# A change to a kernel

A Trainium2 kernel in raw Bass. Each change is traced through the code before it is run; then its result is given, and at the end why.

## The inputs

From the reference program:

~~~python
D_MODEL = 1024
BATCH = 1
SEQ = 512
DEPTH = 1
DEC_BATCH = 8
DEC_SEQ = 1
PAST_LEN = 4096
PAGE_SIZE = 128
D_MIX = D_MODEL
D_NSA = D_MIX // 2
D_CONV = D_MIX - D_NSA
HEAD_DIM = 64
N_HEADS = D_NSA // HEAD_DIM
N_KV = 2
GQ = N_HEADS // N_KV
CONV_W = 3
CMP_STRIDE = 16
CMP_RATIO = 2
CMP_LEN = CMP_STRIDE * CMP_RATIO
CMP_HIDDEN = 2 * HEAD_DIM
SLC_LEN = 64
N_SELECT = 16
WINDOW = 512
WIN_QBLOCK = 128
SLC_QBLOCK = 32
N_BUCKETS = 32
MAX_DISTANCE = 128
N_GROUPS = 4
N_EXP = 8
TOP_K = 2
D_FF = 256
ALPHA = (2 * DEPTH) ** 0.25
BETA = (8 * DEPTH) ** -0.25
NEG = -1e30
FORCE = 1e6
N_IN = D_NSA + 6 * N_KV * HEAD_DIM + 3 * N_HEADS + 3 * D_CONV
kernel_name = 'hymba_conv_nsa_hmoe_decode_step'
~~~

## The kernel

This version passes the check below. Parts that the changes do not touch are left out, as marked.

~~~python
from contextlib import ExitStack
import math
import numpy as np
import concourse.bass as bass
from concourse import mybir
F32 = mybir.dt.float32
I32 = mybir.dt.int32
U32 = mybir.dt.uint32
ACT = mybir.ActivationFunctionType
ALU = mybir.AluOpType
AX = mybir.AxisListType.X
ds = bass.ds
P = 128
D = 1024
KT = D // P
SEQ, DB = 512, 8
TOK = SEQ + DB
HALF = TOK // 2
QT = SEQ // P
TT = QT + 1
HD, NKV, GQ = 64, 2, 4
NH = NKV * GQ
DG = NH * HD
# ... lines 24 to 31 left out
NCMP = CHUNKS - 1
PCH = SEQ // STRIDE
PCMP = PCH - 1
# ... lines 35 to 40 left out
NEG = -1e30
# ... lines 42 to 48 left out
CAP = 96
# ... lines 50 to 52 left out
O_KV = DG
# ... lines 54 to 96 left out
    at, out = 0, {}
# ... lines 98 to 103 left out
class Own:
    def __init__(self, engine, sem):
        self.engine, self.sem, self.n, self.turn = engine, sem, 0, None
    def did(self, instruction):
        instruction.then_inc(self.sem, 1)
        self.n += 1
    def settle(self):
        self.engine.wait_ge(self.sem, self.n if self.turn is None else self.turn + self.n)
    def enter(self, turn, per):
        self.turn, self.start, self.per = turn * per, self.n, per
# ... lines 114 to 121 left out
def project(nc, ctx, io, psum, long, mid):
    def sb(name, shape, dt=F32):
        return ctx.enter_context(nc.sbuf_tensor(name, shape, dt))
    def sem(name):
        return ctx.enter_context(nc.semaphore(name))
# ... lines 127 to 133 left out
    rows_in = sb("rows_in", [16, DG])
# ... lines 135 to 147 left out
    def cA(name, rows=P):
        at, full = io.where[name]
        return hA[0:rows, at:at + full.shape[1]]
    def c0(name, rows=P):
        return long.c0(name, rows)
    ident = c0("ident")
# ... lines 154 to 177 left out
    def _(sp):
        for t in range(QT):
            sp.dma_start(xin[:, t, :], io.x_prompt[0, t * P:(t + 1) * P, :]).then_inc(x_loaded, 16)
        sp.dma_start(xin[0:DB, QT, :], io.x_sample.rearrange("b s d -> (b s) d")).then_inc(x_loaded, 16)
        for c in range(2):
            for g in range(NKV):
                for i in range(2):
                    col = g * GQ * HD + (2 * c + i) * HD
                    sp.dma_start(wring[:, c, :, i * P + g * HD:i * P + (g + 1) * HD],
                                 w_in[:, :, col:col + HD]).then_inc(w_loaded[c], 16)
        sp.dma_start(wgate[:, :, :], w_in[:, :, O_GATE:O_GATE + GATES]).then_inc(gate_w_loaded, 16)
        for c in range(2):
            sp.wait_ge(mtile, 2 * c + 2)
            col = O_KV + 3 * c * P
            sp.dma_start(wring[:, c, :, :], w_in[:, :, col:col + 3 * P]).then_inc(w_loaded[c], 16)
# ... lines 193 to 207 left out
        sp.dma_start(io.new_kv_sample, long.kvtok[0:DB, QT, 0:4 * KVW]).then_inc(stores, 16)
        sp.dma_start(io.fresh, long.kvtok[0:DB, QT, :]).then_inc(stores, 16)
        sp.dma_start(io.new_win_sample[:, WIN - 1, :], long.kvtok[0:DB, QT, 4 * KVW:]).then_inc(stores, 16)
# ... lines 211 to 213 left out
        sp.wait_ge(stores, 16 * (2 * QT + 6 + DB + 1))
    @block.scalar
    def _(act):
        act.dma_start(long.consts[:, :], io.c0).then_inc(consts_loaded, 16)
        act.dma_start(hA[:, :], io.cA).then_inc(consts_loaded, 16)
        act.dma_start(rows_in[:, :], io.state_conv.rearrange("b j c -> (b j) c")).then_inc(small_loaded, 16)
# ... lines 220 to 238 left out
        for m in range(11):
# ... lines 240 to 243 left out
            elif m < 10:
                act.copy(kvT[:, m - 4, 0:HALF], src).then_inc(mt_act, 1)
# ... lines 246 to 249 left out
        for t in range(TT):
            n = P if t < QT else DB
            act.wait_ge(kvt_made, 2 * t + 1)
            act.copy(long.kvtok[0:n, t, 0:4 * P], psum[0:n, 6, :]).then_inc(kvt_act, 1)
        act.wait_ge(mt_dve, 10)
        for i in range(2):
            for g in range(NKV):
                for par in range(2):
                    src = kvT[g * HD:(g + 1) * HD, i, 0:SEQ].rearrange(
                        "p (c j q) -> p q j c", q=2, j=JP)[:, par]
                    act.copy(mid.xTp[par * HD:(par + 1) * HD, 2 * i + g, :, :], src).then_inc(relaid, 1)
        act.wait_ge(relaid, 8)
        with act.Fori(0, CT) as ct:
            for h in range(2):
# ... lines 264 to 266 left out
                act.copy(chT[:, h * HALF:(h + 1) * HALF], psum[:, 4 + h, 0:HALF]).then_inc(mt_act, 1)
    @block.tensor
    def _(pe):
# ... lines 270 to 338 left out
        for t in range(TT):
# ... lines 340 to 349 left out
            pe.transpose(psum[0:n, 7, 2 * P:2 * P + GATES], gateT[:, t * P:t * P + n],
                         ident[0:GATES, 0:GATES]).then_inc(kvt_made, 1)
# ... lines 352 to 369 left out
    def _(dve):
        own = Own(dve, own_dve)
# ... lines 372 to 380 left out
        def small_tables():
# ... lines 382 to 392 left out
            dve.tensor_tensor(mid.idx[:, :, :],
                              mid.pages[:, :].unsqueeze(2).to_broadcast([P, 16, 16]),
                              cA("cidx").unsqueeze(1).to_broadcast([P, 16, 16]), ALU.add).then_inc(misc_dve, 1)
# ... lines 396 to 422 left out
        for t in range(TT):
# ... lines 424 to 426 left out
            dve.tensor_copy(long.gates[0:n, t, :], psum[0:n, 7, 2 * P:2 * P + GATES]).then_inc(kvt_dve, 1)
# ... lines 428 to 434 left out
        dve.sem_inc(mt_cc, 1)
        dve.sem_inc(mt_cb, 1)
        with dve.Fori(0, CT) as ct:
# ... lines 438 to 456 left out
            dve.tensor_copy(ukeep[:, ds(ct, 1), :], u[:, SEQ:SEQ + 10].unsqueeze(1)).then_inc(u_made, 1)
# ... lines 458 to 471 left out
def compress(nc, ctx, io, psum, long, mid):
    def sb(name, shape, dt=F32):
        return ctx.enter_context(nc.sbuf_tensor(name, shape, dt))
    def sem(name):
        return ctx.enter_context(nc.semaphore(name))
    w1 = sb("w1", [P, 2, NJ, P])
    w2 = sb("w2", [P, 2, HD])
    cT = sb("cT", [P, 2, NKV, JP, CHUNKS])
# ... lines 480 to 488 left out
    st = sb("st", [NH, 2, 4])
    pT = sb("pT", [P, 2, 4 * NH])
    ident = long.c0("ident")
# ... lines 492 to 520 left out
        (use for use in TICKET if use[2] == (0 if use[0] == "c" else 1)), key=TICKET.get))}
    @block.sync
    def _(sp):
# ... lines 524 to 528 left out
        def window(b, u, landed):
            sp.dma_start(wraw[:, u, :, :].rearrange("p t c -> p (t c)"),
                         io.cache_win[ds(b, 1)].rearrange("b (p t) c -> (b p) (t c)", t=4)
                         ).then_inc(win_loaded[u], 16)
            sp.wait_ge(win_loaded[u], landed)
            sp.dma_start(wraw[0:1, u, 0, :], io.fresh[ds(b, 1), 4 * KVW:]).then_inc(win_new[u], 16)
# ... lines 535 to 550 left out
    def _(pe):
# ... lines 552 to 558 left out
        def transposes(b, unit, fills):
# ... lines 560 to 563 left out
            for f in fills:
                done = b * 8 + 4 * unit + f // 2
                pe.wait_ge(c_act if f % 2 else c_dve, (done if unit == 0 and f < 2 else done - 1) + 1)
                for j in range(2):
                    for h in range(2):
                        last = pe.transpose(psum[:, f % 4, j * CHUNKS + h * P:j * CHUNKS + (h + 1) * P],
                                            mid.raw[:, 2 * u + h, 2 * f + j, n * KVW:(n + 1) * KVW], ident)
# ... lines 571 to 595 left out
        def use(b, kind, u, i):
# ... lines 597 to 599 left out
            if kind == "w" and i == 0:
                pe.wait_ge(win_loaded[u], b * 8 + 16)
                pe.wait_ge(win_new[u], b * 8 + 16)
                for n in range(4):
                    last = pe.transpose(psum[:, 7, n * P:(n + 1) * P], wraw[:, u, n, 0:KVW], ident)
# ... lines 605 to 610 left out
            elif (kind, i) in (("w", 2), ("c", 1)):
                pe.wait_ge(prob_made, b * 2 + SOFT[kind, u] + 1)
                for n in range(4 if kind == "w" else 2):
                    m = NCMP - P if kind == "c" and n == 1 else P
                    last = pe.matmul(psum[0:m, 7, n * NH:(n + 1) * NH], sc[:, x, n * P:n * P + m],
                                     ident[0:NH, 0:NH], start=True, stop=True)
            elif kind == "w":
                for g in range(NKV):
                    for n in range(4):
                        last = pe.matmul(psum[0:HD, 7, g * GQ:(g + 1) * GQ],
                                         wraw[:, u, n, KVW + g * HD:KVW + (g + 1) * HD],
                                         pT[:, 1, n * NH + g * GQ:n * NH + (g + 1) * GQ], start=n == 0, stop=n == 3)
            else:
                pe.wait_ge(o_dve, b * 2 + 2 * u + 3)
                for g in range(NKV):
                    for n in range(2):
                        m = P if n == 0 else NCMP - P
                        last = pe.matmul(psum[0:HD, 7, g * GQ:(g + 1) * GQ], vc[0:m, n, g * HD:(g + 1) * HD],
                                         pT[0:m, 0, n * NH + g * GQ:n * NH + (g + 1) * GQ], start=n == 0, stop=n == 1)
# ... lines 630 to 644 left out
        for n in range(4):
            for r in range(2):
                for j in range(JP):
                    last = pe.matmul(psum[:, 4, n * 32:n * 32 + PCMP], w1[:, n // 2, r * JP + j, :],
                                     mid.xTp[:, n, j, r:r + PCMP], start=r + j == 0, stop=r + j == JP)
        last.then_inc(h_made, 1)
        pe.wait_ge(h_act, 4 * DB + 1)
        for g in range(NKV):
            pe.matmul(psum[g * HD:(g + 1) * HD, 6, 0:PCMP], w2[:, 0, :], hid[:, 0, g * 32:g * 32 + PCMP],
                      start=True, stop=True)
            last = pe.matmul(psum[0:PCMP, 6, P + g * HD:P + (g + 1) * HD], hid[:, 0, 64 + g * 32:64 + g * 32 + PCMP],
# ... lines 656 to 658 left out
    def _(act):
        act.wait_ge(bias_read, 1)
        def rows_in(b, unit, fills):
            for f in fills:
                act.wait_ge(c_made, b * 16 + 8 * unit + f + 1)
                for g in range(NKV):
                    for j in range(2):
                        last = act.copy(cT[j * HD:(j + 1) * HD, unit % 2, g, f, :],
                                        psum[g * HD:(g + 1) * HD, f % 4, j * CHUNKS:(j + 1) * CHUNKS])
                last.then_inc(c_act, 1)
        act.sem_inc(c_act, 1)
        with act.Fori(0, DB // 2) as pair:
            b = pair * 2
            rows_in(b, 0, range(1, JP, 2))
            for s in range(8):
                if s < 6:
                    rows_in(b, s // 2 + 1, range(4 * (s % 2) + 1, 4 * (s % 2) + 4, 2))
                act.wait_ge(h_made, b * 4 + s + 1)
                n = s % 4 // 2
                act.activation(hid[:, s % 2, 0:NCMP], psum[:, 4 + s % 2, 0:NCMP], ACT.Gelu_apprx_tanh,
                               bias=cbias[:, n:n + 1]).then_inc(h_act, 1)
                for kind, u, i in PLAN[s] + (PLAN[8] if s == 7 else []):
                    if (kind, i) in (("c", 0), ("w", 1)):
# ... lines 682 to 684 left out
                        act.activation(ex[:, x, 0:m], sc[:, x, 0:m], ACT.Exp, bias=st[:, x, 0:1],
                                       accum_out=st[:, x, 1:2]).then_inc(exp_made, 1)
        act.wait_ge(h_made, 4 * DB + 1)
        own = Own(act, own_act)
        own.did(act.activation(hid[:, 0, 0:64].rearrange("p (g c) -> p g c", c=32)[:, :, 0:PCMP],
                               psum[:, 4, 0:64].rearrange("p (g c) -> p g c", c=32)[:, :, 0:PCMP],
                               ACT.Gelu_apprx_tanh, bias=cbias[:, 0:1]))
        act.activation(hid[:, 0, 64:128].rearrange("p (g c) -> p g c", c=32)[:, :, 0:PCMP],
                       psum[:, 4, 64:128].rearrange("p (g c) -> p g c", c=32)[:, :, 0:PCMP],
                       ACT.Gelu_apprx_tanh, bias=cbias[:, 1:2]).then_inc(h_act, 1)
    @block.vector
    def _(dve):
        own = Own(dve, own_dve)
        dve.wait_ge(bias_made, 1)
        dve.tensor_copy(cbias[:, :], psum[:, 7, 0:2]).then_inc(bias_read, 1)
        def rows_in(b, unit, fills):
            for f in fills:
                dve.wait_ge(c_made, b * 16 + 8 * unit + f + 1)
                for g in range(NKV):
                    for j in range(2):
                        last = dve.tensor_copy(cT[j * HD:(j + 1) * HD, unit % 2, g, f, :],
                                               psum[g * HD:(g + 1) * HD, f % 4, j * CHUNKS:(j + 1) * CHUNKS])
                last.then_inc(c_dve, 1)
# ... lines 708 to 716 left out
        def use(b, kind, u, i):
# ... lines 718 to 721 left out
            elif (kind, i) in (("c", 0), ("w", 1)):
                m = NCMP if kind == "c" else WIN
                bias = long.b_cs[:, 0:NCMP] if kind == "c" else long.b_win[:, :]
                n = b * 2 + SOFT[kind, u] + 1
                dve.tensor_tensor(sc[:, x, 0:m], psum[0:NH, 7, 0:m], bias, ALU.add).then_inc(b_dve, 1)
                dve.wait_ge(b_dve, b * USES + TICKET[kind, u, i] + 2)
                dve.tensor_reduce(st[:, x, 0:1], sc[:, x, 0:m], AX, ALU.max, negate=True).then_inc(neg_max, 1)
                dve.wait_ge(exp_made, n)
                own.did(dve.reciprocal(st[:, x, 2:3], st[:, x, 1:2]))
                own.settle()
                dve.tensor_scalar(sc[:, x, 0:m], ex[:, x, 0:m], st[:, x, 2:3], None, ALU.mult).then_inc(prob_made, 1)
            elif (kind, i) == ("w", 2):
                dve.tensor_copy(pT[:, 1, 0:4 * NH], psum[:, 7, 0:4 * NH]).then_inc(b_dve, 1)
            elif (kind, i) == ("c", 1):
# ... lines 736 to 738 left out
                own.settle()
                for n in range(2):
                    m = P if n == 0 else NCMP - P
                    own.did(dve.tensor_reduce(long.pgT[0:m, n, ds(b * 2 + 2 * u, 2)],
                                              pT[0:m, 0, n * NH:(n + 1) * NH].rearrange("p (g r) -> p g r", g=NKV),
                                              AX, ALU.add))
            else:
                dve.tensor_copy(long.oT[:, x, ds(b * 8 + 8 * u, 8)], psum[0:HD, 7, 0:NH]).then_inc(b_dve, 1)
        dve.sem_inc(c_dve, 1)
        dve.sem_inc(o_dve, 1)
        dve.sem_inc(b_dve, 1)
        with dve.Fori(0, DB // 2) as pair:
            b = pair * 2
            own.enter(pair, 12)
            rows_in(b, 0, range(0, JP, 2))
            for u in range(2):
                dve.tensor_copy(q8[:, u, :], long.q8[:, ds(b + u, 1), :].rearrange("p a h -> p (a h)")
                                ).then_inc(q_staged, 1)
            for s in range(8):
                if s < 6:
                    rows_in(b, s // 2 + 1, range(4 * (s % 2), 4 * (s % 2) + 4, 2))
# ... lines 760 to 768 left out
        own.did(dve.tensor_copy(long.kcp[:, :], psum[:, 6, 0:PCMP]))
        own.did(dve.tensor_copy(long.vcp[:, :], psum[0:PCMP, 6, P:2 * P]))
def select(nc, ctx, io, psum, long):
    def sb(name, shape, dt=F32):
        return ctx.enter_context(nc.sbuf_tensor(name, shape, dt))
    def sem(name):
        return ctx.enter_context(nc.semaphore(name))
    R = DB * NKV
# ... lines 777 to 779 left out
    at = sb("at", [R, 2, 8], U32)
# ... lines 781 to 786 left out
    row = sb("row", [R, 16])
# ... lines 788 to 794 left out
    made, read = sem("s_made"), sem("s_read")
# ... lines 796 to 803 left out
    def _(pe):
# ... lines 805 to 812 left out
        pe.transpose(psum[0:16, 2, 0:R], row[:, :], c0("ident", R)[:, 0:R])
# ... lines 814 to 824 left out
    def _(dve):
        own = Own(dve, own_dve)
        def then(instruction):
            own.did(instruction)
            own.settle()
# ... lines 830 to 835 left out
        then(dve.match_replace(rest_[:, :], top[:, 0, :], imp[:, :], NEG))
# ... lines 837 to 849 left out
        then(dve.tensor_tensor(hot[:, :, :], c0("iota", R)[:, 0:PAGES].unsqueeze(1).to_broadcast([R, 16, PAGES]),
                               page[:, :].unsqueeze(2).to_broadcast([R, 16, PAGES]), ALU.is_equal))
        dve.wait_ge(made, 2)
        then(dve.tensor_copy(tabs[:, :], psum[0:R, 1, 0:PAGES]))
        then(dve.tensor_tensor(hot[:, :, :], hot[:, :, :],
                               tabs[:, :].unsqueeze(1).to_broadcast([R, 16, PAGES]), ALU.mult))
        then(dve.tensor_reduce(row[:, :], hot[:, :, :], AX, ALU.add))
# ... lines 857 to 866 left out
                                  spread[:, :].rearrange("p (j r) -> p j r", r=R),
                                  c0("pos64"), None, ALU.add))
def attend(nc, ctx, io, psum, long):
    def sb(name, shape, dt=F32):
        return ctx.enter_context(nc.sbuf_tensor(name, shape, dt))
    def sem(name):
        return ctx.enter_context(nc.semaphore(name))
    ITEMS = NKV * QT
    RING = 4
    skew = sb("skew", [P, NH, HW])
    qs = sb("qs", [P, SEQ])
    bs = sb("bs", [P, NKV, 2 * P])
# ... lines 879 to 890 stand in the diff
    pT = sb("pT_d", [P, 2, 8 * NH])
    ss = sb("ss_d", [NH, 2, 4])
    ident = long.c0("ident")
# ... lines 894 to 900 stand in the diff
    fresh_in = [sem(f"sel_fresh{s}") for s in range(RING)]
    staged = sem("sel_staged")
    k_made, k_act, k_dve = sem("k_made"), sem("k_act"), sem("k_dve")
    q_staged = sem("sel_q")
    y_made, y_biased, y_max, y_exp, y_prob = sem("y_made"), sem("y_biased"), sem("y_max"), sem("y_exp"), sem("y_prob")
    p_made, p_read = sem("p_made"), sem("p_read")
    v_made, v_read = sem("v_made"), sem("v_read")
    g_made, g_read = sem("g_made"), sem("g_read")
    own_dve, own_act = sem("own_dve_d"), sem("own_act_d")
    block = ctx.enter_context(nc.Block())
    def item(n):
        return n // QT, n % QT, P * (n % QT + 1)
    @block.sync
    def _(sp):
        hankel = bass.AP(io.vhan.tensor, 0, [[1, P], [HCOLS, NH], [1, HW]])
        sp.dma_start(skew[:, :, :], hankel).then_inc(skew_loaded, 16)
        for b in range(RING):
            for g in range(NKV):
                sp.dma_start(sel[SLC:SLC + 1, b, g, 7, :], io.fresh[b:b + 1, 2 * KVW:4 * KVW]).then_inc(fresh_in[b], 16)
        for b in range(RING, DB):
            sp.wait_ge(v_made, b - RING + 2)
            for g in range(NKV):
# ... lines 923 to 925 left out
    def _(pool):
        with pool.Fori(0, DB // RING) as four:
            for s in range(RING):
                pool.wait_ge(v_made, four * (s + 1) + 1)
                pool.tensor_copy(sel_stage[:, s, :], long.sel_idx[:, ds(four * 2 * RING + 2 * s, 2), :].rearrange(
# ... lines 931 to 933 left out
                for g in range(NKV):
                    for j in range(8):
                        m = P if j < 7 else SLC
                        pool.indirect_dma_start(
                            sel[0:m, s, g, j, :], None, io.cache_rows,
                            bass.IndirectOffsetOnAxis(ap=sel_stage[0:m, s, g * 8 + j:g * 8 + j + 1], axis=0)
                        ).then_inc(gathered[s], 16)
    @block.tensor
    def _(pe):
        pe.sem_inc(v_made, 1)
        pe.sem_inc(o_made, 1)
        def scores(r, n):
# ... lines 946 to 986 stand in the diff
            pe.wait_ge(gathered[s % RING], 256 * (b // RING + 1))
            pe.wait_ge(fresh_in[s % RING], 32 * (b // RING + 1))
            for g in range(NKV):
                for h in range(2):
                    k = 2 * b + g
                    if k >= 2:
                        pe.wait_ge(k_act if h else k_dve, k - 1)
                    for j in range(4):
                        m = P if 4 * h + j < 7 else SLC + 1
                        last = pe.transpose(psum[:, 2 * h + g, j * P:j * P + m],
                                            sel[0:m, s % RING, g, 4 * h + j, 0:KVW], ident[0:m, 0:m])
# ... lines 998 to 1007 left out
        def sample_values(b):
# ... lines 1009 to 1011 left out
            for j in range(8):
                m = P if j < 7 else SLC + 1
                last = pe.transpose(psum[0:m, 6, j * NH:(j + 1) * NH], sc[:, b % 2, j * P:j * P + m], ident[0:NH, 0:NH])
# ... lines 1015 to 1018 left out
            for g in range(NKV):
                for j in range(8):
                    m = P if j < 7 else SLC + 1
                    last = pe.matmul(psum[0:HD, 7, g * GQ:(g + 1) * GQ],
                                     sel[0:m, b % RING, g, j, KVW + g * HD:KVW + (g + 1) * HD],
                                     pT[0:m, b % 2, j * NH + g * GQ:j * NH + (g + 1) * GQ], start=j == 0, stop=j == 7)
            last.then_inc(v_made, 1)
        pe.wait_ge(o_read, GQ * ITEMS + 1)
        for b in range(DB + 1):
            if b < DB:
                keys(b, b)
                sample_scores(b)
            if b:
                sample_values(b - 1)
        pe.wait_ge(v_read, DB)
        for x in range(3):
            for h in range(NH):
                last = pe.transpose(psum[0:DB, x, h * HD:(h + 1) * HD], long.oT[:, x, h::NH], ident[0:HD, 0:HD])
        last.then_inc(g_made, 1)
    @block.scalar
    def _(act):
        def exps(r, n):
# ... lines 1041 to 1050 stand in the diff
            act.copy(prT[:, n % 2, 0, 0:w], psum[:, 5, 0:w]).then_inc(t_act, 1)
# ... lines 1052 to 1062 stand in the diff
                    rows = slice(g * HD, (g + 1) * HD)
                    act.wait_ge(k_made, 4 * b + 2 * g + 2)
                    act.copy(ksT[rows, b % 2, 512:SELK], psum[rows, 2 + g, 0:SELK - 512]).then_inc(k_act, 1)
                act.wait_ge(y_max, b + 1)
                act.activation(sc[:, b % 2, 0:SELK], sc[:, b % 2, 0:SELK], ACT.Exp, bias=ss[:, b % 2, 0:1],
                               accum_out=ss[:, b % 2, 1:2]).then_inc(y_exp, 1)
    @block.vector
# ... lines 1070 to 1121 stand in the diff
                own.did(dve.tensor_copy(bs[:, g, ::-1], head[:, 384:640]))
                for t in range(QT):
# ... lines 1124 to 1131 stand in the diff
                    biases(r, n + 2)
                merge(r, n)
        own.leave(GQ)
        for b in range(DB + 1):
            if b < DB:
                dve.tensor_copy(q8[:, b % 2, :], long.q8[:, b, :]).then_inc(q_staged, 1)
                for g in range(NKV):
                    rows = slice(g * HD, (g + 1) * HD)
                    dve.wait_ge(k_made, 4 * b + 2 * g + 1)
                    dve.tensor_copy(ksT[rows, b % 2, 0:512], psum[rows, g, :]).then_inc(k_dve, 1)
                dve.wait_ge(y_made, b + 1)
                s = sc[:, b % 2, :]
                own.did(dve.tensor_tensor(
                    s[:, 0:1024].rearrange("p (k n) -> p k n", n=SLC),
                    long.flag62[:, b, :].unsqueeze(2).to_broadcast([NH, 16, SLC]),
                    long.b_cs[:, NCMP + SLC:NCMP + 2 * SLC].unsqueeze(1).to_broadcast([NH, 16, SLC]), ALU.mult))
                own.settle()
                own.did(dve.tensor_copy(s[:, 14 * SLC:15 * SLC], long.b_cs[:, NCMP:NCMP + SLC]))
                own.did(dve.tensor_copy(s[:, SELK - 1:SELK], long.b_cs[:, NCMP + 2 * SLC:NCMP + 2 * SLC + 1]))
                own.settle()
# ... lines 1152 to 1154 left out
                own.settle()
                dve.wait_ge(y_biased, b + 1)
                dve.tensor_reduce(ss[:, b % 2, 0:1], s[:, 0:SELK], AX, ALU.max, negate=True).then_inc(y_max, 1)
                dve.wait_ge(y_exp, b + 1)
                own.did(dve.reciprocal(ss[:, b % 2, 2:3], ss[:, b % 2, 1:2]))
                own.settle()
# ... lines 1161 to 1169 left out
        out = long.otok[0:DB, QT, :].rearrange("p (h d) -> p h d", d=HD)
        gates = long.gates[0:DB, QT, :].rearrange("p (h x) -> p h x", x=3)
        tmp = qs[0:DB, :].rearrange("p (h d) -> p h d", d=HD)
        for x, gate in enumerate((0, 2, 1)):
            own.did(dve.tensor_tensor(out if x == 0 else tmp, psum[0:DB, x, :].rearrange("p (h d) -> p h d", d=HD),
                                      gates[:, :, gate:gate + 1].to_broadcast([DB, NH, HD]), ALU.mult))
            own.settle()
            if x:
                own.did(dve.tensor_tensor(out, out, tmp, ALU.add))
                own.settle()
def mix(nc, ctx, io, psum, long):
    def sb(name, shape, dt=F32):
        return ctx.enter_context(nc.sbuf_tensor(name + "_mix", shape, dt))
    def sem(name):
        return ctx.enter_context(nc.semaphore(name + "_mix"))
# ... lines 1185 to 1206 left out
    at_e = sb("at", [P, TT, 8], U32)
# ... lines 1208 to 1210 left out
    both = sb("both", [P, TT, EX])
# ... lines 1212 to 1227 left out
    ident = long.c0("ident")
    consts = sb("consts", [P, io.cE.shape[1]])
    def c_e(name):
        at, full = io.where[name]
# ... lines 1232 to 1252 left out
    def rows(t):
        return P if t < QT else DB
    @block.sync
    def _(sp):
        for t in range(TT):
            src = io.x_prompt[0, t * P:(t + 1) * P, :] if t < QT else io.x_sample[:, 0, :]
# ... lines 1259 to 1279 left out
    def _(pe):
        def turn(t):
# ... lines 1282 to 1284 left out
            for k in range(CT):
                last = pe.transpose(psum[:, 4, k * P:k * P + m], long.otok[0:m, t, k * P:(k + 1) * P], ident[0:m, 0:m])
# ... lines 1287 to 1295 left out
        def transpose_x1(t):
# ... lines 1297 to 1301 left out
            for k in range(KT):
                last = pe.transpose(psum[:, 6 + k // 4, (k % 4) * P:(k % 4) * P + m], xa[0:m, t, k::KT],
                                    ident[0:m, 0:m])
# ... lines 1305 to 1319 left out
        def rank(t):
# ... lines 1321 to 1326 left out
            if t == QT:
# ... lines 1328 to 1368 left out
    def _(act):
        def squares(t):
            m = rows(t)
            return act.activation(junk[0:m, t, :], long.otok[0:m, t, :], ACT.Square, accum_out=rms[0:m, t, 0:1])
# ... lines 1373 to 1383 left out
        for t in range(TT):
# ... lines 1385 to 1388 left out
            act.activation(xa[0:m, t, :], xa[0:m, t, :], ACT.Identity, bias=mv[0:m, t, 3:4],
# ... lines 1390 to 1393 left out
            act.copy(xT[:, 0:4, 0:m], psum[:, 6, :].rearrange("p (k n) -> p k n", n=P)[:, :, 0:m]).then_inc(xt_act, 1)
        act.wait_ge(exp_asked, 1)
        act.activation(ex[:, :, :], ex[:, :, :], ACT.Exp).then_inc(exp_made, 1)
    @block.vector
    def _(dve):
        own = Own(dve, own_dve)
        def then(instruction):
            own.did(instruction)
            own.settle()
        def gains(half, n):
            return long.gains[:, half * CT:(half + 1) * CT].unsqueeze(2).to_broadcast([P, CT, n])
# ... lines 1405 to 1417 left out
        def route(t):
# ... lines 1419 to 1427 left out
            then(dve.tensor_tensor(mul_le[0:m, :, :],
                                   log[0:m, t, NG:LOG].rearrange("p (g e) -> p e g", e=NE),
                                   hot_g[0:m, :].unsqueeze(1).to_broadcast([m, NE, NG]), ALU.mult))
            then(dve.tensor_reduce(le[0:m, t, :], mul_le[0:m, :, :], AX, ALU.add))
# ... lines 1432 to 1434 left out
            then(dve.scalar_tensor_tensor(pick[0:m, t, 1:3], pick[0:m, t, 0:1].to_broadcast([m, 2]), float(NE),
                                          pick[0:m, t, 1:3], ALU.mult, ALU.add))
            then(dve.tensor_tensor(hot[0:m, t, :, :], iota[0:m, 0:EX].unsqueeze(1).to_broadcast([m, 2, EX]),
                                   pick[0:m, t, 1:3].unsqueeze(2).to_broadcast([m, 2, EX]), ALU.is_equal))
# ... lines 1439 to 1443 left out
        def ranked(t):
            m = rows(t)
            dve.wait_ge(rank_made, t + 1)
            if t == QT:
                own.did(dve.tensor_copy(count[:, 0:EX], psum[0:1, 5, 2 * LOG:2 * LOG + EX]))
            dve.tensor_tensor(ranks[0:m, t, :, :], hot[0:m, t, :, :],
                              psum[0:m, 5, LOG:LOG + EX].unsqueeze(1).to_broadcast([m, 2, EX]),
                              ALU.mult).then_inc(rank_read, 1)
        own.did(dve.memset(rms[:, :, :], 1.0 * DG))
        for part in (log, top_g, top_e, pick, hot, both, ranks):
            last = dve.memset(part[:, QT:TT], 0.0)
            own.did(last)
        then(dve.memset(lg8[:, :, :], NEG))
# ... lines 1457 to 1463 left out
        own.did(dve.tensor_copy(rms[:, 0:QT, 1:2], psum[:, 5, 0:QT].unsqueeze(2)))
        dve.tensor_copy(rms[0:DB, QT, 1:2], psum[0:DB, 5, QT:TT]).then_inc(ssq_read, 1)
# ... lines 1466 to 1469 left out
        then(dve.reciprocal(rms[:, :, :], rms[:, :, :]))
        for t in range(TT):
# ... lines 1472 to 1486 left out
            own.settle()
# ... lines 1488 to 1492 left out
            then(dve.reciprocal(mv[0:m, t, 2:3], mv[0:m, t, 2:3]))
# ... lines 1494 to 1508 left out
        own.did(dve.tensor_reduce(place[:, 0, :, :], ranks[:, :, :, :], AX, ALU.add))
        own.settle()
        then(dve.tensor_tensor(over[:, :, :], rank_.unsqueeze(2).to_broadcast([P, 2 * TT, PASSES - 1]),
                               steps[:, :].unsqueeze(1).to_broadcast([P, 2 * TT, PASSES - 1]), ALU.is_ge))
        then(dve.tensor_reduce(pass_, over[:, :, :], AX, ALU.add))
        own.did(dve.scalar_tensor_tensor(pos, pass_, -float(CAP), rank_, ALU.mult, ALU.add))
        own.did(dve.scalar_tensor_tensor(place[:, 3, :, :], place[:, 1, :, :], float(EX), expert, ALU.mult, ALU.add))
        own.settle()
# ... lines 1517 to 1521 left out
        own.settle()
        dve.tensor_tensor(hot_pos[:, :, :], iota[:, 0:CAP].unsqueeze(1).to_broadcast([P, 2 * TT, CAP]),
                          pos.unsqueeze(2).to_broadcast([P, 2 * TT, CAP]), ALU.is_equal).then_inc(slot_hot, 1)
        then(dve.tensor_reduce(count[:, EX:EX + 1], count[:, 0:EX], AX, ALU.max))
        then(dve.tensor_scalar(count[:, EX + 2:EX + 1 + PASSES], steps[0:1, :], count[:, EX:EX + 1], None, ALU.is_lt))
        then(dve.tensor_reduce(count[:, EX + 1:EX + 2], count[:, EX + 2:EX + 1 + PASSES], AX, ALU.add))
        own.did(dve.tensor_scalar(long.passes[:, 0:1], count[:, EX + 1:EX + 2], 1.0, None, ALU.add))
        own.did(dve.tensor_scalar(long.passes[:, 1:2], count[:, EX + 1:EX + 2], 1.0, float(EX // 4), ALU.add, ALU.mult))
        own.did(dve.tensor_tensor(ex[:, :, 0:NG], log[:, :, 0:NG], top_g[:, :, 0:1].to_broadcast([P, TT, NG]),
# ... lines 1531 to 1536 left out
        own.settle()
# ... lines 1538 to 1542 left out
        own.did(dve.tensor_reduce(share[:, :, 0:1], ex[:, :, 0:NG], AX, ALU.add))
        own.did(dve.tensor_scalar(share[:, :, 1:2], ex[:, :, NG:NG + 1], 1.0, None, ALU.add))
        own.settle()
        then(dve.tensor_tensor(share[:, :, 0:1], share[:, :, 0:1], share[:, :, 1:2], ALU.mult))
        then(dve.reciprocal(long.weights[:, :, 0:1], share[:, :, 0:1]))
        then(dve.tensor_tensor(long.weights[:, :, 1:2], long.weights[:, :, 0:1], ex[:, :, NG:NG + 1], ALU.mult))
def experts(nc, io, psum, long):
    with ExitStack() as ctx:
        def sb(name, shape, dt=F32):
            return ctx.enter_context(nc.sbuf_tensor(name + "_exp", shape, dt))
        def sem(name):
            return ctx.enter_context(nc.semaphore(name + "_exp"))
# ... lines 1555 to 1569 left out
        ident = long.c0("ident")[0:CAP, 0:CAP]
# ... lines 1571 to 1597 left out
        def _(pool):
# ... lines 1599 to 1605 left out
            pool.sem_inc(y_free, 1)
# ... lines 1607 to 1610 left out
            with pool.Fori(0, turns) as turn:
                for u in range(RING):
                    s = (u + 3) % RING
                    pool.wait_ge(t_made[s], turn + (u + 3) // RING + 1)
                    pool.tensor_copy(stage[:, s:s + 1], long.table[:, ds(turn * RING + u + 3, 1)]).then_inc(staged, 1)
# ... lines 1616 to 1619 left out
                    pool.tensor_copy(to[:, u:u + 1], long.dest[:, ds(n, 1)]).then_inc(to_staged, 1)
# ... lines 1621 to 1631 left out
        def _(pe):
            turns = pe.value_load(long.passes[0:1, 1:2], min_val=TURNS, max_val=PASSES * TURNS)
            def turned(s, fills, before):
# ... lines 1635 to 1637 left out
                for k in range(KT):
                    bank, col = k // 4, (k % 4) * CAP
                    last = pe.matmul(psum[:, bank, col:col + CAP], x[:, s, k::KT], ident, start=True, stop=True)
                last.then_inc(t_made[s], 1)
            for s in range(RING):
                pe.sem_inc(y_made[s], 1)
                pe.sem_inc(t_made[s], 1)
# ... lines 1645 to 1671 left out
        def _(act):
            turns = act.value_load(long.passes[0:1, 1:2], min_val=TURNS, max_val=PASSES * TURNS)
            def rows_in():
                act.copy(xT[:, 0:KT // 2, :].rearrange("p k n -> p (k n)"), psum[:, 0, 0:half]).then_inc(xt_act, 1)
            act.sem_inc(y_act, 1)
            act.wait_ge(t_made[0], 2)
            rows_in()
            with act.Fori(0, turns) as turn:
                for s in range(RING):
# ... lines 1681 to 1687 left out
                    act.copy(y[:, s, 0:512], psum[0:CAP, 6, :]).then_inc(y_act, 1)
        @block.vector
        def _(dve):
            turns = dve.value_load(long.passes[0:1, 1:2], min_val=TURNS, max_val=PASSES * TURNS)
            def rows_in():
                dve.tensor_copy(xT[:, KT // 2:KT, :].rearrange("p k n -> p (k n)"), psum[:, 1, 0:half]
                                ).then_inc(xt_dve, 1)
            dve.sem_inc(y_dve, 1)
# ... lines 1696 to 1712 left out
        def sb(name, shape, dt=F32):
            return ctx.enter_context(nc.sbuf_tensor(name + "_fin", shape, dt))
        def sem(name):
            return ctx.enter_context(nc.semaphore(name + "_fin"))
# ... lines 1717 to 1760 left out
            def then(instruction):
                own.did(instruction)
                own.settle()
# ... lines 1764 to 1789 left out
    def sb(stack, name, shape, dt=F32):
        return stack.enter_context(nc.sbuf_tensor(name, shape, dt))
    with attention:
        long.otok = sb(attention, "otok", [P, TT, DG])
        long.sel_idx = sb(attention, "sel_idx", [P, DB * NKV, 8], I32)
        long.flag62 = sb(attention, "flag62", [NH, DB, 16])
# ... lines 1796 to 1815 left out
        def sb(stack, name, shape, dt=F32):
            return stack.enter_context(nc.sbuf_tensor(name, shape, dt))
        psum = whole.enter_context(nc.psum_tensor("psum", [P, 8, 512], F32))
        long, mid = Store(), Store()
        long.consts = sb(whole, "consts", [P, io.c0.shape[1]])
        long.zT = sb(whole, "zT", [P, CT, TOK])
        long.gains = sb(whole, "gains", [P, 2 * CT])
        long.gates = sb(whole, "gates", [P, TT, GATES])
        long.table = sb(whole, "table", [CAP, SLOTS + 3], I32)
        long.dest = sb(whole, "dest", [CAP, SLOTS], I32)
        long.weights = sb(whole, "weights", [P, TT, 2])
        long.passes = sb(whole, "passes", [1, 2], I32)
        def c0(name, rows=P):
            at, full = io.where[name]
            return long.consts[0:rows, at:at + full.shape[1]]
        long.c0 = c0
        with ExitStack() as attention:
            long.qT = sb(attention, "qT", [P, GQ, TOK])
            long.kT = sb(attention, "kT", [P, 2, TOK])
# ... lines 1835 to 1840 left out
            long.kcp = sb(attention, "kcp", [P, PCMP])
            long.vcp = sb(attention, "vcp", [PCMP, KVW])
# ... lines 1843 to 1882 left out
        at = 0
# ... lines 1884 to 1941 left out
~~~

## The check

Each version is built for the chip and then run in the instruction-level simulator with its race detector on. The run must end, and the outputs must be finite and agree with the reference within bounds. A version can fail by a data race, a semaphore race, a deadlock, NaN or inf, wrong values, a read of memory that it has not written, or a refusal by the build. The simulator fills memory that was never written with NaN and refuses most reads of bytes that still belong to an earlier tile.

## Change 1, to the kernel above

~~~diff
--- before.py
+++ after.py
@@ -879,12 +879,14 @@
     bc = sb("bc", [P, NKV, QT, PCMP])
     pr = sb("pr", [P, 2, 2, SEQ])
     prT = sb("prT", [P, 2, 2, SEQ])
-    pc = sb("pc", [P, 2, 32])
-    pcT = sb("pcT", [PCMP, 2, P])
-    st = sb("st_p", [P, 4, 4, 4])
+    pc = sb("pc", [P, ITEMS, 32])
+    pcT = sb("pcT", [PCMP, ITEMS, P])
+    cst = sb("st_c", [P, 4, ITEMS])
+    st = sb("st_p", [P, 4, 2, 4])
     sel = sb("sel", [P, RING, NKV, 8, 2 * KVW])
     sel_stage = sb("sel_stage", [P, RING, NKV * 8], I32)
     apart = sb("apart_d", [P, 1])
+    part = sb("part_d", [P, 2, HD])
     ksT = sb("ksT", [P, 2, 1024])
     q8 = sb("q8_d", [P, 2, NH])
     sc = sb("sc_d", [NH, 2, 1024])
@@ -894,7 +896,8 @@
     skew_loaded = sem("skew_loaded")
     staged_q, staged_b = sem("staged_q"), sem("staged_b")
     s_made, s_max, s_exp = sem("s_scores"), sem("s_max"), sem("s_exp")
-    c_biased = sem("c_biased")
+    cs_made, cs_shifted, cs_exp, cs_prob = sem("cs_made"), sem("cs_shifted"), sem("cs_exp"), sem("cs_prob")
+    ct_made, ct_act, ct_dve = sem("ct_made"), sem("ct_act"), sem("ct_dve")
     t_made, t_act, t_dve = sem("t_made"), sem("t_act"), sem("t_dve")
     o_made, o_read = sem("o_made_d"), sem("o_read_d")
     gathered = [sem(f"sel_gathered{s}") for s in range(RING)]
@@ -946,41 +949,61 @@
             g, t, w = item(n)
             rows = slice(g * HD, (g + 1) * HD)
             for x in range(2):
-                pe.matmul(psum[:, 2 * (n % 2) + x, 0:w], qs[rows, t * P:(t + 1) * P], long.kT[rows, x, 0:w],
-                          start=True, stop=True)
-            pe.matmul(psum[:, 4, 0:PCMP], qs[rows, t * P:(t + 1) * P], long.kcp[rows, :],
-                      start=True, stop=True).then_inc(s_made, 1)
+                last = pe.matmul(psum[:, 2 * (n % 2) + x, 0:w], qs[rows, t * P:(t + 1) * P],
+                                 long.kT[rows, x, 0:w], start=True, stop=True)
+            last.then_inc(s_made, 1)
+        def compressed_scores(r):
+            for n in range(ITEMS):
+                g, t, w = item(n)
+                rows = slice(g * HD, (g + 1) * HD)
+                last = pe.matmul(psum[:, 4 + g, t * 32:t * 32 + PCMP], qs[rows, t * P:(t + 1) * P], long.kcp[rows, :],
+                                 start=True, stop=True)
+            last.then_inc(cs_made, 1)
+        def compressed_transposes(r):
+            pe.wait_ge(cs_prob, r + 1)
+            for n in range(ITEMS):
+                last = pe.matmul(psum[0:PCMP, 4 + n // QT, (n % QT) * P:(n % QT + 1) * P], pc[:, n, 0:PCMP], ident,
+                                 start=True, stop=True)
+            last.then_inc(ct_made, 1)
         def transposes(r, n):
             g, t, w = item(n)
+            if n == 0:
+                pe.wait_ge(ct_act, r + 1)
             pe.wait_ge(s_exp, r * ITEMS + n + 1)
-            pe.wait_ge(c_biased, r * ITEMS + min(n + 2, ITEMS))
-            pe.matmul(psum[0:PCMP, 4, P:2 * P], pc[:, n % 2, 0:PCMP], ident, start=True, stop=True)
             for x in range(2):
                 for k in range(t + 1):
-                    last = pe.transpose(psum[:, 5 + x, k * P:(k + 1) * P], pr[:, n % 2, x, k * P:(k + 1) * P], ident)
+                    out, p = psum[:, 5 + x, k * P:(k + 1) * P], pr[:, n % 2, x, k * P:(k + 1) * P]
+                    if x == 0 and k == 0:
+                        last = pe.matmul(out, p, ident, start=True, stop=True)
+                    else:
+                        last = pe.transpose(out, p, ident)
             last.then_inc(t_made, 1)
         def values(r, n):
             g, t, w = item(n)
+            if n == 0:
+                pe.wait_ge(ct_dve, r + 1)
             pe.wait_ge(t_act, r * ITEMS + n + 1)
-            pe.wait_ge(t_dve, r * ITEMS + n + 2)
-            pe.wait_ge(o_read, r * ITEMS + n + 1)
+            pe.wait_ge(t_dve, r * ITEMS + n + 1)
+            if n:
+                pe.wait_ge(o_read, r * ITEMS + n)
+            bank = 4 if n % 2 else 7
             for x in range(2):
                 col = (3 + 2 * x) * KVW + g * HD
                 for k in range(t + 1):
-                    pe.matmul(psum[:, 7, x * HD:(x + 1) * HD], prT[:, n % 2, x, k * P:(k + 1) * P],
+                    pe.matmul(psum[:, bank, x * HD:(x + 1) * HD], prT[:, n % 2, x, k * P:(k + 1) * P],
                               long.kvtok[:, k, col:col + HD], start=k == 0, stop=k == t)
-            pe.matmul(psum[:, 7, 2 * HD:3 * HD], pcT[:, n % 2, :], long.vcp[:, g * HD:(g + 1) * HD],
+            pe.matmul(psum[:, bank, 2 * HD:3 * HD], pcT[:, n, :], long.vcp[:, g * HD:(g + 1) * HD],
                       start=True, stop=True).then_inc(o_made, 1)
         with pe.Fori(0, GQ) as r:
             pe.wait_ge(staged_q, r + 1)
-            pe.wait_ge(t_dve, r * ITEMS + 1)
+            pe.wait_ge(o_read, r * ITEMS + 1)
+            compressed_scores(r)
             scores(r, 0)
-            pe.wait_ge(c_biased, r * ITEMS + 1)
             scores(r, 1)
+            compressed_transposes(r)
             for n in range(ITEMS):
                 transposes(r, n)
                 if n + 2 < ITEMS:
-                    pe.wait_ge(t_dve, r * ITEMS + n + 2)
                     scores(r, n + 2)
                 values(r, n)
         def keys(b, s):
@@ -1041,10 +1064,9 @@
             g, t, w = item(n)
             act.wait_ge(s_max, r * ITEMS + n + 1)
             for x in range(2):
-                act.activation(pr[:, n % 2, x, 0:w], psum[:, 2 * (n % 2) + x, 0:w], ACT.Exp,
-                               bias=st[:, n % 4, x, 0:1], accum_out=st[:, n % 4, x, 1:2])
-            act.activation(pc[:, n % 2, 0:PCMP], pc[:, n % 2, 0:PCMP], ACT.Exp,
-                           bias=st[:, n % 4, 2, 0:1], accum_out=st[:, n % 4, 2, 1:2]).then_inc(s_exp, 1)
+                last = act.activation(pr[:, n % 2, x, 0:w], psum[:, 2 * (n % 2) + x, 0:w], ACT.Exp,
+                                      bias=st[:, n % 4, x, 0:1], accum_out=st[:, n % 4, x, 1:2])
+            last.then_inc(s_exp, 1)
         def rows_in(r, n):
             g, t, w = item(n)
             act.wait_ge(t_made, r * ITEMS + n + 1)
@@ -1052,11 +1074,15 @@
         with act.Fori(0, GQ) as r:
             act.wait_ge(o_made, r * ITEMS + 1)
             act.copy(qs[:, :], long.qT[:, ds(r, 1), 0:SEQ].rearrange("p a n -> p (a n)")).then_inc(staged_q, 1)
+            act.wait_ge(cs_shifted, r + 1)
+            act.activation(pc[:, :, 0:PCMP], pc[:, :, 0:PCMP], ACT.Exp).then_inc(cs_exp, 1)
             exps(r, 0)
+            act.wait_ge(ct_made, r + 1)
+            act.copy(pcT[:, QT:ITEMS, :].rearrange("p n q -> p (n q)"), psum[0:PCMP, 5, :]).then_inc(ct_act, 1)
             for n in range(ITEMS):
-                rows_in(r, n)
                 if n + 1 < ITEMS:
                     exps(r, n + 1)
+                rows_in(r, n)
         for b in range(DB + 1):
             if b < DB:
                 for g in range(NKV):
@@ -1070,52 +1096,64 @@
     def _(dve):
         own = Own(dve, own_dve)
         dve.sem_inc(o_read, 1)
-        dve.sem_inc(t_dve, 1)
         dve.wait_ge(skew_loaded, 16)
+        def compressed_shift(r):
+            dve.wait_ge(cs_made, r + 1)
+            c = pc[:, :, 0:PCMP]
+            then(dve.tensor_tensor(c.rearrange("p (g t) c -> p g t c", g=NKV),
+                                   psum[:, 4:6, 0:QT * 32].rearrange("p g (t c) -> p g t c", c=32)[:, :, :, 0:PCMP],
+                                   bc[:, :, :, :], ALU.add))
+            then(dve.tensor_reduce(cst[:, 0, :], c, AX, ALU.max, negate=True))
+            then(dve.tensor_scalar(cst[:, 0, :], cst[:, 0, :], -0.1 * NEG, None, ALU.min))
+            dve.tensor_tensor(c, c, cst[:, 0, :].unsqueeze(2).to_broadcast([P, ITEMS, PCMP]), ALU.add
+                              ).then_inc(cs_shifted, 1)
+        def compressed_weights(r):
+            c = pc[:, :, 0:PCMP]
+            dve.wait_ge(cs_exp, r + 1)
+            then(dve.tensor_reduce(cst[:, 1, :], c, AX, ALU.add))
+            then(dve.tensor_scalar(cst[:, 1, :], cst[:, 1, :], 0.5, None, ALU.max))
+            then(dve.reciprocal(cst[:, 2, :], cst[:, 1, :]))
+            for g in range(NKV):
+                own.did(dve.tensor_tensor(cst[:, 3, g * QT:(g + 1) * QT].unsqueeze(2),
+                                          cst[:, 2, g * QT:(g + 1) * QT].unsqueeze(2),
+                                          long.gates[:, 0:QT, ds(r * 3 + g * GQ * 3, 1)], ALU.mult))
+            own.settle()
+            dve.tensor_tensor(c, c, cst[:, 3, :].unsqueeze(2).to_broadcast([P, ITEMS, PCMP]), ALU.mult
+                              ).then_inc(cs_prob, 1)
+        def compressed_in(r):
+            dve.wait_ge(ct_made, r + 1)
+            dve.tensor_copy(pcT[:, 0:QT, :].rearrange("p n q -> p (n q)"), psum[0:PCMP, 4, :]).then_inc(ct_dve, 1)
         def biases(r, n):
             g, t, w = item(n)
-            s, k = r * ITEMS + n, n % 4
-            dve.wait_ge(s_made, s + 1)
-            dve.tensor_tensor(pc[:, n % 2, 0:PCMP], psum[:, 4, 0:PCMP], bc[:, g, t, :], ALU.add).then_inc(c_biased, 1)
+            banks = psum[:, 2 * (n % 2):2 * (n % 2) + 2, :]
+            dve.wait_ge(s_made, r * ITEMS + n + 1)
             v = min(w, 2 * P)
-            for x in range(2):
-                bank = psum[:, 2 * (n % 2) + x, w - v:w]
-                own.did(dve.tensor_tensor(bank, bank, bs[:, g, 2 * P - v:2 * P], ALU.add))
-            own.settle()
-            dve.wait_ge(c_biased, s + 1)
-            for x in range(2):
-                own.did(dve.tensor_reduce(st[:, k, x, 0:1], psum[:, 2 * (n % 2) + x, 0:w], AX, ALU.max, negate=True))
-            own.did(dve.tensor_reduce(st[:, k, 2, 2:3], pc[:, n % 2, 0:PCMP], AX, ALU.max, negate=True))
-            own.settle()
-            dve.tensor_scalar(st[:, k, 2, 0:1], st[:, k, 2, 2:3], -0.1 * NEG, None, ALU.min).then_inc(s_max, 1)
+            then(dve.tensor_tensor(banks[:, :, w - v:w], banks[:, :, w - v:w],
+                                   bs[:, g, 2 * P - v:2 * P].unsqueeze(1).to_broadcast([P, 2, v]), ALU.add))
+            dve.tensor_reduce(st[:, n % 4, :, 0:1], banks[:, :, 0:w], AX, ALU.max, negate=True).then_inc(s_max, 1)
         def rows_in(r, n):
             g, t, w = item(n)
             dve.wait_ge(t_made, r * ITEMS + n + 1)
-            own.did(dve.tensor_copy(pcT[:, n % 2, :], psum[0:PCMP, 4, P:2 * P]))
             dve.tensor_copy(prT[:, n % 2, 1, 0:w], psum[:, 6, 0:w]).then_inc(t_dve, 1)
         def merge(r, n):
             g, t, w = item(n)
             s, k = r * ITEMS + n, n % 4
             dve.wait_ge(s_exp, s + 1)
-            own.did(dve.tensor_scalar(st[:, k, 0:3, 2:3], st[:, k, 0:3, 1:2], 0.5, None, ALU.max))
-            own.settle()
-            own.did(dve.reciprocal(st[:, k, 0:3, 3:4], st[:, k, 0:3, 2:3]))
-            own.settle()
-            col = r * 3 + g * GQ * 3
-            own.did(dve.tensor_tensor(st[:, k, 0:2, 2:3], st[:, k, 0:2, 3:4],
-                                      long.gates[:, t, ds(col + 1, 2)].unsqueeze(2), ALU.mult))
-            own.did(dve.tensor_tensor(st[:, k, 2, 2:3], st[:, k, 2, 3:4], long.gates[:, t, ds(col, 1)], ALU.mult))
-            own.settle()
+            then(dve.reciprocal(st[:, k, :, 3:4], st[:, k, :, 1:2]))
+            then(dve.tensor_tensor(st[:, k, :, 2:3], st[:, k, :, 3:4],
+                                   long.gates[:, t, ds(r * 3 + g * GQ * 3 + 1, 2)].unsqueeze(2), ALU.mult))
             dve.wait_ge(o_made, s + 2)
             out = long.otok[:, t, ds(r * HD + g * GQ * HD, HD)]
-            own.did(dve.tensor_scalar(out, psum[:, 7, 0:HD], st[:, k, 0, 2:3], None, ALU.mult))
+            bank = psum[:, 4 if n % 2 else 7, :]
+            then(dve.tensor_scalar(part[:, 0, :], bank[:, 0:HD], st[:, k, 0, 2:3], None, ALU.mult))
+            then(dve.scalar_tensor_tensor(part[:, 1, :], bank[:, HD:2 * HD], st[:, k, 1, 2:3], part[:, 0, :],
+                                          ALU.mult, ALU.add))
+            dve.tensor_tensor(out, bank[:, 2 * HD:3 * HD], part[:, 1, :], ALU.add).then_inc(o_read, 1)
+        def then(instruction):
+            own.did(instruction)
             own.settle()
-            own.did(dve.scalar_tensor_tensor(out, psum[:, 7, HD:2 * HD], st[:, k, 1, 2:3], out, ALU.mult, ALU.add))
-            own.settle()
-            dve.scalar_tensor_tensor(out, psum[:, 7, 2 * HD:3 * HD], st[:, k, 2, 2:3], out,
-                                     ALU.mult, ALU.add).then_inc(o_read, 1)
         with dve.Fori(0, GQ) as r:
-            own.enter(r, NKV * (1 + QT) + ITEMS * (2 + 3 + 1 + 4 + 2))
+            own.enter(r, NKV * (1 + QT) + 3 + 5 + ITEMS * (1 + 4))
             dve.wait_ge(o_read, r * ITEMS + 1)
             for g in range(NKV):
                 head = skew[:, ds(r + g * GQ, 1), :].rearrange("p a y -> p (a y)")
@@ -1124,8 +1162,11 @@
                     first = 480 + P * t
                     own.did(dve.tensor_copy(bc[:, g, t, ::-1], head[:, first - 16 * (PCMP - 1):first + 1:16]))
             own.settle()
+            compressed_shift(r)
             biases(r, 0)
+            compressed_weights(r)
             biases(r, 1)
+            compressed_in(r)
             for n in range(ITEMS):
                 rows_in(r, n)
                 if n + 2 < ITEMS:
~~~

### Trace

1. Hunks in order.
   - Buffers: `pc` and `pcT` go from 2 slots to ITEMS=8, `st` shrinks to [P,4,2,4], `cst` and `part` are new.
   - Semaphores: `c_biased` goes; `cs_made/shifted/exp/prob` and `ct_made/act/dve` come.
   - PE: `scores` uses banks 0-3 only. `compressed_scores` and `compressed_transposes` use banks 4 and 5. `transposes` uses banks 5 and 6, with its first piece now a matmul. `values` alternates between banks 7 and 4. Wait counts change.
   - ACT: one Exp over `pc`, a copy into `pcT[:, QT:ITEMS]`, and `exps(n+1)` before `rows_in(n)`.
   - DVE: the initial `t_dve` increment goes, three compressed helpers are added, `biases` and `merge` are rewritten, and the `own.enter` figure changes.

2. Does `own.enter(r, NKV * (1 + QT) + 3 + 5 + ITEMS * (1 + 4))` match what the body counts? The `bs` and `bc` copies give 2*(1+4)=10. `compressed_shift` has three `then` calls; its last add goes to `cs_shifted`. `compressed_weights` has three `then` calls plus two `own.did`, which is 5. `biases` counts 1, `merge` 4, and `rows_in` none. The sum is 10+8+40=58, the stated figure. `then` is defined after the helpers but before the loop calls them, so its name is bound.

3. Does the head of a turn deadlock? Take r=0.
   - ACT passes `o_made` 1 from the initial increment and posts `staged_q`.
   - PE passes `o_read` 1, then runs `compressed_scores`, scores 0 and scores 1, and waits for `cs_prob` 1.
   - DVE takes `cs_made` 1, posts `cs_shifted`, takes `s_made` 1 and posts `s_max` 1, then waits for `cs_exp` 1.
   - ACT's Exp needs only `cs_shifted`, so `cs_exp` arrives and DVE posts `cs_prob`. `biases(1)` needs `s_made` 2, already posted.
   - PE posts `ct_made`; ACT, past `exps(0)`, posts `ct_act`; DVE posts `ct_dve`. No cycle appears.

4. Does the steady loop lock, now that `exps(n+1)` precedes `rows_in(n)`? At n=3, ACT waits for `s_max` 5, from `biases(4)` in DVE trip 2. That needs `scores(4)`, issued in PE trip 2 after `transposes(2)`, which needs `s_exp` 3 from `exps(2)`, issued earlier on ACT. `values(2)` needs `t_act` 3; `rows_in(2)` follows `exps(3)`, whose `biases(3)` ran in DVE trip 1. At n=7 there is no further exps, and `rows_in(7)` waits only for `t_made` 8. The chain always points backwards.

5. Counts after dropping the initial `t_dve`: DVE's `rows_in(n)` brings it to r*8+n+1, exactly what `values` waits for. `o_read` still starts at 1. For n of 2 and more, `values(n)` waits for r*8+n, which holds after `merge(n-2)`, the last reader of that bank. At n=0 the wait `pe.wait_ge(o_read, r * ITEMS + 1)` at the top of the turn covers it.

6. Banks 4 and 5, the likeliest collision; the Trainium skill's PSUM page says two engines in one bank and quadrant at once raise an error.
   - `compressed_scores(r)` follows every earlier merge through `o_read`. Bank 5's last ACT read precedes `values(r-1,7)` through `t_act`.
   - `compressed_transposes` overwrites both banks after `cs_prob`, which DVE posts after its reads.
   - `transposes(r,0)` enters bank 5 after `ct_act`; `values(r,1)` enters bank 4 after `ct_dve`, waited for at n=0. ACT copies bank 5 while DVE copies bank 4, so they are disjoint.
   - `transposes(n)` rewrites banks 5 and 6 only after `values(n-1)` waited for both copies.

7. Could g=0 and g=1 matmuls, on row tiles 0-63 and 64-127, share a bank concurrently? `psum[:, 4 + g, ...]` puts them in different banks.

8. Banks 0-3: `scores(n+2)` no longer waits for `t_dve` or `c_biased`. It follows `transposes(n)`, which waited for `s_exp` n+1, and ACT posts that after `s_max`, so both readers of that pair are finished. The last turn's banks are covered by `s_exp` 8 in `transposes(7)`.

9. SBUF rings.
   - `pr[:, (n+1)%2]` was last read by `transposes(n-1)`; ACT ran `rows_in(n-1)`, which waits for `t_made` n, before `exps(n+1)`. Across turns, `rows_in(7)` closes it.
   - `prT` slot n%2 is rewritten after `t_made` n+1, which lies behind `values(n-2)` on the PE, whose matmuls complete in program order.
   - `pcT` of turn r-1 is read last by `values(7)`; ACT and DVE write again behind `ct_made`, later on PE. Slots 0-3 are read after `ct_dve`, slots 4-7 after `ct_act`.
   - `pc` is rewritten after DVE's earlier `ct_made` wait.

10. `part[:, 1, :]` is read by the final add of `merge(n)`, which is not in `own`, and rewritten in `merge(n+1)`. Between them DVE settles on the reciprocal and later instructions issued after that add. The vector queue is strict FIFO, and existing `rows_in` code in `compress` increments only on the last of four copies, so a later completion covers it.

11. Shapes and operands.
   - The first add has [P,2,4,31] operands; PSUM needs three free dims (512, 32, 1) and the others collapse. The scalar-operand page calls this form three 3-D patterns, with partitions carried separately, so it fits.
   - Each DVE instruction has at most one PSUM input. The `biases` reduce writes [P,2,1], a form used elsewhere (`share[:, :, 0:1]`).
   - Column 31 of each 32 is never written and `0:PCMP` excludes it.
   - `pcT[:, QT:ITEMS, :]` flattens to 512, all of bank 5.

12. Has-written bits: every matmul here starts and stops alone, or finishes its group before the next start in that bank. The matmul at `x == 0 and k == 0` clears bank 5's bits before the transposes, so leftover compressed data cannot be added to.

13. Values: a fully masked row has max -1e30; the negation, capped at 1e29, shifts scores to -9e29, Exp gives 0, the sum 0 becomes 0.5, and the weight is zero. Other rows sum to at least 1. Gate column `r*3 + g*GQ*3` equals the old `col`, with +1 for the other two. The 0.5 floor dropped from `merge` protected only the compressed part, since each window row includes its own position and sums to at least 1. Scaling before the values matmul is linear.

14. Space: growth is 768+3072+128+512-128 = 4352 bytes per partition. HW and other sizes are left out, so no total can be formed. Other uses of `c_biased` could only be in unseen lines.

15. Weighing: no race, lock or wrong index was found. The riskiest access is `values(r,1)` writing bank 4, just drained by DVE; `pe.wait_ge(ct_dve, r + 1)` closes it. The remaining doubts are unseen space and a builder rule. The forecast is a pass.

Verdict before the run: it passes the check (chance of passing: 86 in 100).

### Result

The version passed the check.

## Why change 1 passed

A near version failed with a data race:

~~~text
PsumBankConflict: PSUM bank conflict (core 0): PE WRITE(psum) and the earlier PE WRITE(psum) both use PSUM bank 4, partitions 0-31, and nothing orders them: the earlier instruction is PE instruction #1854 and engine PE is only synchronized with PE instructions through #1850. PSUM collision: two Tensor Engine matmuls from different row tiles (stationary operands at SBUF partitions 0 and 64, tiling mode 64x128) write the same PSUM bank quadrant (partitions 0-127 and 0-127) without ordering. The PE array runs different row tiles of one tiling mode concurrently; on trn2 this is NRT error 1004 (PSUM_COLLISION) at 4 or more fp32 columns per matmul and silently wrong sums at 1-2 columns.
[cut]
~~~

From that version to this one:

~~~diff
--- before.py
+++ after.py
@@ -957,5 +957,5 @@
                 g, t, w = item(n)
                 rows = slice(g * HD, (g + 1) * HD)
-                last = pe.matmul(psum[:, 4, n * 32:n * 32 + PCMP], qs[rows, t * P:(t + 1) * P], long.kcp[rows, :],
+                last = pe.matmul(psum[:, 4 + g, t * 32:t * 32 + PCMP], qs[rows, t * P:(t + 1) * P], long.kcp[rows, :],
                                  start=True, stop=True)
             last.then_inc(cs_made, 1)
@@ -1097,11 +1097,11 @@
         own = Own(dve, own_dve)
         dve.sem_inc(o_read, 1)
-        dve.sem_inc(t_dve, 1)
         dve.wait_ge(skew_loaded, 16)
         def compressed_shift(r):
             dve.wait_ge(cs_made, r + 1)
             c = pc[:, :, 0:PCMP]
-            then(dve.tensor_tensor(c, psum[:, 4, 0:ITEMS * 32].rearrange("p (n c) -> p n c", c=32)[:, :, 0:PCMP],
-                                   bc[:, :, :, :].rearrange("p g t c -> p (g t) c"), ALU.add))
+            then(dve.tensor_tensor(c.rearrange("p (g t) c -> p g t c", g=NKV),
+                                   psum[:, 4:6, 0:QT * 32].rearrange("p g (t c) -> p g t c", c=32)[:, :, :, 0:PCMP],
+                                   bc[:, :, :, :], ALU.add))
             then(dve.tensor_reduce(cst[:, 0, :], c, AX, ALU.max, negate=True))
             then(dve.tensor_scalar(cst[:, 0, :], cst[:, 0, :], -0.1 * NEG, None, ALU.min))
~~~

The easiest place to break was `compressed_scores`. Its eight matmuls run back to back with no wait between them. Items 0-3 (g=0) take rows 0-63 of `qs` and `long.kcp`; items 4-7 (g=1) take rows 64-127. These are two row tiles of one 64x128 tiling mode.

The PSUM page of the Trainium skill states that different row tiles may not access one PSUM bank at the same time, and that software must order them. The message states the same rule.

The near version wrote `psum[:, 4, n * 32:n * 32 + PCMP]`, so both row tiles landed in bank 4. The message names operands "at SBUF partitions 0 and 64" and an earlier PE #1854, with PE synchronized only through #1850. The pair is likely the last g=0 matmul and a g=1 matmul. Disjoint columns do not help, since the rule goes by bank and quadrant.

This version writes `psum[:, 4 + g, t * 32:t * 32 + PCMP]`, so g=0 keeps bank 4 and g=1 has bank 5. `compressed_shift` follows by reading `psum[:, 4:6, 0:QT * 32]`, four 32-column blocks from each bank. Later writers of banks 4 and 5 are held by `cs_prob`, `ct_act` and `ct_dve`. A run on the chip: not run.

The trace in hindsight. The forecast was right. Step 7 decided it: it asked whether the row tiles 0-63 and 64-127 could share a bank, and closed that with `psum[:, 4 + g, ...]`, one of the lines that differ from the near version. The near version also kept the initial `dve.sem_inc(t_dve, 1)` of step 5, which would let `values(n)` pass its `t_dve` wait one copy early; the message does not concern it.

Recounted: 10+8+40=58 in step 2, and 768+3072+128+512-128=4352 bytes in step 14.

Step 15 names `values(r,1)` on bank 4 as the riskiest access; `ct_dve` does close it, but the near run shows that the row tiles of step 7 were the sharper risk. Steps 14 and 15 left space and unseen uses of `c_biased` open because lines are left out, and step 15 also a builder rule; the pass settles these for this build.

To carry over. When matmuls of one tiling mode whose stationary operands start at different SBUF partitions are batched without a wait or an explicit drain between them, check that no two row tiles write the same PSUM bank and quadrant, for example by giving each row tile its own PSUM bank. Disjoint columns of one bank are not enough.
